# A change to a kernel

A Trainium2 kernel in raw Bass. Each change is traced through the code before it is run; then its result is given, and at the end why.

## The inputs

From the reference program:

~~~python
D_MODEL = 1024
BATCH = 1
SEQ = 512
DEPTH = 1
DEC_BATCH = 8
DEC_SEQ = 8
PAST_LEN = 4096
PAGE_SIZE = 128
N_META = 16
MLA_HEADS = 8
MLA_NOPE = 64
MLA_ROPE = 32
MLA_V = 64
MLA_KV_LORA = 256
MLA_Q_LORA = 768
MLA_SCALE = (MLA_NOPE + MLA_ROPE) ** -0.5
DSA_HEADS = 8
DSA_HEAD_DIM = 64
DSA_SCALE = DSA_HEAD_DIM ** -0.5
IDX_HEADS = 8
IDX_DIM = 64
TOPK_MAX = 256
D_FF = 2816
CONV_W = 3
ROPE_THETA = 10000.0
EPS = 1e-6
Q_BLOCK = 128
NEG_INF = -1e30
MIX_SIZES = (MLA_Q_LORA, MLA_KV_LORA, MLA_ROPE,
             DSA_HEADS * DSA_HEAD_DIM, DSA_HEADS * DSA_HEAD_DIM, DSA_HEADS * DSA_HEAD_DIM,
             IDX_HEADS * IDX_DIM, IDX_DIM, IDX_HEADS, D_MODEL, D_MODEL)
D_IN = (MLA_Q_LORA + MLA_KV_LORA + MLA_ROPE + 3 * DSA_HEADS * DSA_HEAD_DIM
        + IDX_HEADS * IDX_DIM + IDX_DIM + IDX_HEADS + 2 * D_MODEL)
kernel_name = 'mla_dsa_gated_hybrid_step'
~~~

The reference program's inputs, by name, type and shape:

~~~text
x_prompt: float32 [1, 512, 1024]
x_sample: float32 [8, 8, 1024]
cache_mla_ckv: float32 [1, 320, 128, 256]
cache_mla_kpe: float32 [1, 320, 128, 32]
cache_dsa_k: float32 [1, 320, 128, 8, 64]
cache_dsa_v: float32 [1, 320, 128, 8, 64]
cache_idx_k: float32 [1, 320, 128, 64]
state_ffn_conv: float32 [1, 8, 2, 2816]
page_table: int32 [8, 32]
meta_tokens: float32 [16, 1024]
norm1_g: float32 [1, 1024]
w_in: float32 [1, 1024, 5224]
g_q: float32 [1, 768]
g_kv: float32 [1, 256]
w_uq: float32 [1, 768, 8, 96]
w_uk: float32 [1, 256, 8, 64]
w_uv: float32 [1, 256, 8, 64]
w_br_a: float32 [1, 512, 1024]
w_br_b: float32 [1, 512, 1024]
w_o: float32 [1, 1024, 1024]
norm2_g: float32 [1, 1024]
w_ffn_g: float32 [1, 1024, 2816]
w_ffn_u: float32 [1, 1024, 2816]
ffn_conv_w: float32 [1, 3, 2816]
ffn_conv_b: float32 [1, 2816]
w_ffn_d: float32 [1, 2816, 1024]
final_g: float32 [1024]
~~~

## The kernel

This version passes the check below. Parts that the changes do not touch are left out, as marked.

~~~python
from contextlib import ExitStack
import numpy as np
import concourse.bass as bass
import concourse.mybir as mybir
F32 = mybir.dt.float32
I32 = mybir.dt.int32
U32 = mybir.dt.uint32
ACT = mybir.ActivationFunctionType
ALU = mybir.AluOpType
AX = mybir.AxisListType
D = 1024
KD = D // 128
NP = 528
# ... lines 14 to 16 left out
NS = NB * NT
H = 8
# ... lines 19 to 25 left out
NEG = -1e30
TAKEN = -3e38
DUMMY = 3e38
MLA_SCALE = 96.0 ** -0.5
DSA_SCALE = 64.0 ** -0.5
TOPK_P = 132
TOPK_S = 256
NTILE = 5
TW = [128, 128, 128, 128, 80]
NCOL = 592
LAST = 576
# ... lines 37 to 56 left out
class Signals:
# ... lines 58 to 60 left out
        self.last = Last()
    def sem(self, signal):
        name = SHARED.get(signal, signal)
        if name not in self.sems:
            self.sems[name] = self.ctx.enter_context(self.nc.semaphore(name))
        return self.sems[name]
    def tick(self, signal, *key, by=1):
        name = SHARED.get(signal, signal)
        self.count[name] = self.count.get(name, 0) + by
        assert (signal, *key) not in self.now or not key, (signal, key)
        self.now[(signal, *key)] = self.count[name]
        self.last.sem, self.last.value = self.sem(signal), self.count[name]
        return by
    def upto(self, signal, *key):
        return 1 if self.values is None else self.values[(signal, *key)]
# ... lines 76 to 82 left out
        self.mem, self.at, self.end = mem, start, end
    def take(self, *shape, dtype=F32):
        n = int(np.prod(shape))
        assert self.at + n <= self.end, ("SBUF", shape, self.at + n - self.end)
        v = self.mem[:, self.at:self.at + n]
        self.at += n
        if dtype is not F32:
            v = v.bitcast(dtype)
        if len(shape) == 2:
            v = v.rearrange("p (a b) -> p a b", a=shape[0])
        elif len(shape) == 3:
            v = v.rearrange("p (a b c) -> p a b c", a=shape[0], b=shape[1])
        elif len(shape) == 4:
            v = v.rearrange("p (a b c d) -> p a b c d", a=shape[0], b=shape[1], c=shape[2])
        return v
def token_cols(m):
    return slice(128 * m, 128 * m + TW[m])
def trunk(nc, I, O, scratch, events):
    ctx = ExitStack()
    with ctx:
        S = Signals(nc, ctx, events)
        sem, tick, upto, same, last = S.sem, S.tick, S.upto, S.same, S.last
        mem = ctx.enter_context(nc.sbuf_tensor("mem", [128, 53200], F32))
        PS = ctx.enter_context(nc.psum_tensor("PS", [128, 8, 512], F32))
        K = Region(mem, 0, 31000)
# ... lines 108 to 116 left out
        w_i = K.take(5, 8)
# ... lines 118 to 123 left out
        qT, kT, vm = K.take(H, NCOL), K.take(H, NP), K.take(5, 512)
        lent_end = K.at
        qiT, kiT = K.take(4, NCOL), K.take(NCOL)
        qb_at = K.at
        qbT, kbT, vb = K.take(4, NCOL), K.take(4, NCOL), K.take(5, 512)
# ... lines 129 to 156 left out
        ROW = HALF + NT
        pick_scores = mem[:, picks_at:picks_at + ROW]
# ... lines 159 to 171 stand in the diff
        top8_p = P.take(8)
        rows_at = P.at
        rows = P.take(5, 1024)
        q_wide = P.take(2, 512)
        prod_at = P.at
        prod = P.take(1024)
        v_sums = prod[:, 512:1024]
        dots_k = P.take(16, 64)
        sel_at = P.at
        p_sel = P.take(2, 64, 8)
        p_new = P.take(8, 64)
        s_sel = P.take(H, TOPK_S + NS)
        page, phys, hit = picked_up, picked_at, picked_at_up
        row_no = mem[:, picks_at + ROW:picks_at + ROW + 128].bitcast(U32).rearrange("p (a b) -> p a b", a=2)
        wide_tri = mem[:, tables_at:tables_at + 640]
        head_max, head_sum = P.take(8), P.take(8)
# ... lines 188 to 191 left out
        slots = [C2.take(2048) for _ in range(4)]
        slots[3:3] = [mem[:, vb_at:vb_at + 2048]]
        slots += [C.take(2048) for _ in range(3)]
# ... lines 195 to 197 left out
        row_scores = [C.take(ROW) for _ in range(2)]
# ... lines 199 to 255 left out
        banks, before = {}, {}
# ... lines 257 to 303 left out
        def load_x(sp, m):
            dst = x_all[:, m, :]
            if m == 0:
                sp.dma_start(dst[0:NM], I["meta_tokens"]).then_inc(sem(f"x_in{m}"), tick(f"x_in{m}", by=16))
# ... lines 308 to 324 left out
        def load_w(sp, name):
            w = I["w_in"][0].rearrange("(k p) n -> p k n", p=128)
            dst = w_view(name)
# ... lines 328 to 350 left out
        def act_unit(act, u):
# ... lines 352 to 355 left out
            act.wait_ge(sem("product"), upto("product", *u))
# ... lines 357 to 360 left out
            elif kind == "cq":
# ... lines 362 to 364 left out
                act.activation(junk[r, 768:1024], PS[r, b[1], 256:512], ACT.Square,
                                      accum_out=small[r, 32 + 2 * m:33 + 2 * m]).then_inc(
# ... lines 367 to 391 left out
        def act_turn(act, key):
# ... lines 393 to 395 left out
            cols = token_cols(m)
# ... lines 397 to 399 left out
            if kind in ("qi", "qb", "kb") and j == 0:
                dst = {"qi": qiT, "qb": qbT, "kb": kbT}[kind]
# ... lines 402 to 444 left out
            dve.wait_ge(sem("product"), upto("product", *u))
# ... lines 446 to 517 left out
        def pe_unit(pe, u):
# ... lines 519 to 527 left out
            cols = token_cols(m) if kind not in ("kn", "kl", "ql", "wt", "gt") else None
# ... lines 529 to 569 left out
            elif kind == "vm":
                pe.wait_ge(sem("wuv_in"), upto("wuv_in", 0))
                cols = token_cols(m) if m < 4 else slice(LAST, LAST + 16)
# ... lines 573 to 582 left out
            ins.then_inc(sem("product"), tick("product", *u))
# ... lines 584 to 611 left out
            eng.wait_ge(sem("product"), upto("product", "gt", len(gate_tiles) - 1))
# ... lines 613 to 620 left out
        def pe_sturn(pe, key, srcs, width, right=None):
# ... lines 622 to 624 left out
            bank = PS[:, sturn_bank(key), :].rearrange("p (a n) -> p a n", n=width)
# ... lines 626 to 657 left out
        def pe_index(pe):
# ... lines 659 to 673 left out
            def weigh(n):
                b, g = n
                no = index_steps.index(n)
                pe.wait_ge(sem("relued"), upto("relued", n))
                if no == 1:
                    pe.wait_ge(sem("index_new_out"), upto("index_new_out"))
                for part in range(2):
                    src = relu_i[:, 2 * (no % 2) + part, :].rearrange("p (q k) -> p q k", q=4)
                    for u in range(2):
                        for rt, r in enumerate((LO, HI)):
                            out = PS[64 * u:64 * u + 64, 4 + 2 * rt + g, 256 * part:256 * part + 256]
                            ins = pe.matmul(out.rearrange("p (q k) -> p q k", q=4), wb[r, 64 * b:64 * b + 64],
                                            src[r, :, 64 * u:64 * u + 64], start=b == 0 and part == 0,
                                            stop=b == NB - 1, skip_group_check=True)
                ins.then_inc(sem("weighed"), tick("weighed", n))
# ... lines 689 to 791 left out
            sp.dma_start(scratch["qT"], flat(qT)[0:96]).then_inc(sem("heads_stored"), tick("heads_stored", by=16))
            sp.wait_ge(sem("unit_act"), upto("unit_act", "kl", 0))
            sp.dma_start(scratch["kT"], flat(kT)[0:96]).then_inc(sem("heads_stored"), tick("heads_stored", by=16))
# ... lines 795 to 828 left out
        def pe_latent(pe):
            phase_a_done(pe)
            def turn(b, k):
                n = 4 * b + k
                pe.wait_ge(sem(f"ckv_in{n % 8}"), upto(f"ckv_in{n % 8}", n))
                slot = raw_slot(n).rearrange("p (j c) -> p j c", j=8)
                for u in range(2):
                    for f in range(2):
                        pe_sturn(pe, ("c", b, k, u, f),
                                 [slot[:, 4 * u + q, 128 * f:128 * f + 128] for q in range(4)], 128)
# ... lines 839 to 912 left out
            def close(b):
                pe.wait_ge(sem("fold_ready"), upto("fold_ready"))
                pe.wait_ge(sem("o_rows_out"), upto("o_rows_out", b))
                pe_sturn(pe, ("o", b), [o_rows[:, 128 * f:128 * f + 128] for f in range(2)], 64, right=fold)
# ... lines 917 to 928 left out
        def act_latent(act):
            phase_a_done(act)
            def exp(b):
                row = row_scores[b % 2]
                act.wait_ge(sem("neg_max"), upto("neg_max", b))
                act.activation(row, row, ACT.Exp, bias=col[:, b % 2, 0:1], accum_out=col[:, b % 2, 1:2]).then_inc(
                    sem("exped"), tick("exped", b))
# ... lines 936 to 940 left out
            def dots(b):
# ... lines 942 to 966 left out
                if b == NB - 1:
                    act.dma_start(vb[:, 0:4, :], O["new_v_p"][0, 0, 0:512].rearrange("(m p) h d -> p m (h d)", p=128)
                                  ).then_inc(sem("vb_back"), tick("vb_back", by=16))
                    act.dma_start(flat(qT)[0:96], scratch["qT"]).then_inc(sem("heads_back"), tick("heads_back", by=16))
# ... lines 971 to 974 left out
            def outputs(b):
# ... lines 976 to 981 left out
                st = col[:, b % 2, :]
                act.activation(st[:, 5:7], st[:, 0:4:2], ACT.Exp, bias=st[:, 4:5], scale=-1.0).then_inc(
                    sem("halves_exped"), tick("halves_exped", b))
            def close(b):
                act.wait_ge(sem("o_lat_done"), upto("o_lat_done", b))
                act.wait_ge(sem("sum_inverse"), upto("sum_inverse", b))
                act.activation(o_rows, PS[:, 2, 0:KVL], ACT.Copy, scale=col[:, b % 2, 10:11]).then_inc(
                    sem("o_rows_out"), tick("o_rows_out", b))
                act_sturn(act, ("o", b), o_lat[:, :, 64 * b:64 * b + 64],
                          PS[:, sturn_bank(("o", b)), 0:128].rearrange("p (a n) -> p a n", a=2))
# ... lines 992 to 997 left out
            act.copy(oT_s, PS[:, 0, 0:256].rearrange("p (a n) -> p a n", a=4)).then_inc(
# ... lines 999 to 1004 left out
        def pick(dve, link, step):
            r, k = divmod(step, 3)
            top = picked_at[:, 8 * r:8 * r + 8]
            if k == 0:
                link(dve.max(top, pick_scores))
            elif k == 1:
                dve.max_index(picked[:, 8 * r:8 * r + 8], top, pick_scores)
            else:
                link(dve.match_replace(pick_scores, top, pick_scores, TAKEN))
                same(("picks_done",), ("chain_dve",))
        FINDS = NPG + 3 + NT
        def find_rows(dve, link, i):
# ... lines 1017 to 1038 left out
            elif i == NPG + 1:
                dve.scalar_tensor_tensor(out=phys[q], in0=phys[q], scalar=float(PAGE), in1=off_f[q],
                                                op0=ALU.mult, op1=ALU.add).then_inc(
# ... lines 1042 to 1053 left out
        def dve_latent(dve, link):
            phase_a_done(dve)
            dve.memset(flat3(qpe_z), 0.0).then_inc(sem("zeroed"), tick("zeroed"))
            dve.tensor_tensor(fold, ident[:, 0:64], ident[:, 64:128], ALU.add).then_inc(
                sem("fold_ready"), tick("fold_ready"))
            def top(b):
                st = col[:, b % 2, :]
                dve.wait_ge(sem("swapped"), upto("swapped", b))
                link(dve.tensor_copy(st[:, 2:4], PS[:, 3, 0:2]))
                dve.tensor_tensor(st[:, 4:5], st[:, 0:1], st[:, 2:3], ALU.min).then_inc(
                    sem("top_ready"), tick("top_ready", b))
            def divide(b):
                st = col[:, b % 2, :]
# ... lines 1067 to 1071 left out
                dve.tensor_tensor(st[:, 10:11], st[:, 9:10], st[:, 5:6], ALU.mult).then_inc(
                    sem("sum_inverse"), tick("sum_inverse", b))
            scored_so_far = 0
            for b in range(NB):
# ... lines 1076 to 1089 left out
                dve.memset(row[NS:128, HALF:ROW], NEG)
                dve.scalar_tensor_tensor(out=row[0:64, HALF:ROW], in0=PS[0:64, 0, 0:NT],
                                                scalar=MLA_SCALE, in1=causal8[0:64], op0=ALU.mult, op1=ALU.add).then_inc(
                    sem("new_scored"), tick("new_scored", b))
                dve.wait_ge(last.sem, last.value)
# ... lines 1095 to 1097 left out
                    sem("neg_max"), tick("neg_max", b))
            top(NB - 1)
# ... lines 1100 to 1139 stand in the diff
            eng.wait_ge(sem("o_s_done"), upto("o_s_done", 0))
            eng.wait_ge(sem("o_s_out"), upto("o_s_out", 0))
# ... lines 1142 to 1166 stand in the diff
                    pe.wait_ge(sem("pturn_out"), upto("pturn_out", pturns[n - 3]))
                bank = PS[:, 4 + n % 2, :]
                at = 0
                for src in srcs:
                    k, w = src.shape
                    ins = pe.transpose(bank[0:w, at:at + k], src, ident[0:k, 0:k])
                    at += k
                ins.then_inc(sem("pturned"), tick("pturned", t))
            def tiles_of(m):
                return [(128 * k, 128) for k in range(min(m + 1, 4))] + ([(512, 16)] if m == 4 else [])
# ... lines 1177 to 1191 stand in the diff
                if kind == "b" and m == 4:
# ... lines 1193 to 1206 stand in the diff
                    pe.wait_ge(sem("o_b_out"), upto("o_b_out", g - 1))
                for p in range(4):
                    ins = pe.transpose(PS[:, 3, 128 * p:128 * p + 128], v_sums[:, 128 * p:128 * p + 128], ident)
                ins.then_inc(sem("v_turned"), tick("v_turned", g))
            def weigh_rows(x):
                q = x[0]
                g, i = q // 4, q % 4
                if q == 0:
                    for last_one in [x for x in groups_p if x[1] == 4][-2:]:
                        group_read(pe, last_one)
# ... lines 1217 to 1224 left out
                ins.then_inc(sem("v_used"), tick("v_used", q))
                if i == 0 and g:
# ... lines 1227 to 1233 stand in the diff
            act.wait_ge(sem("heads_stored"), upto("heads_stored"))
            act.dma_start(flat(kT)[0:96], scratch["kT"]).then_inc(sem("heads_back"), tick("heads_back", by=16))
            act.dma_start(mem[:, lent_end:qb_at], scratch["qi"]).then_inc(sem("qi_back"), tick("qi_back", by=16))
# ... lines 1237 to 1305 stand in the diff
                w, n = QW[g[1]], step_no[g]
# ... lines 1307 to 1312 stand in the diff
                dve.wait_ge(sem("v_turned"), upto("v_turned", g))
                dve.wait_ge(sem("o_new_out"), upto("o_new_out"))
                c = slice(4 * g, 4 * g + 4)
                for par in range(2):
                    r = slice(64 * par, 64 * par + 64)
                    ins = dve.tensor_tensor(oT_b[r, :, 512 + 4 * g:516 + 4 * g],
                                            PS[r, 3, :].rearrange("p (q n) -> p n q", q=4)[:, par:par + 103:34, :],
                                            prod[r, 0:512].rearrange("p (a b q) -> p b a q", a=4, b=2)[:, par, :, c],
                                            ALU.add)
# ... lines 1322 to 1354 stand in the diff
                else:
# ... lines 1356 to 1387 stand in the diff
        def score_rows(dve, q):
            dve.wait_ge(sem(f"rows_in{q % 5}"), upto(f"rows_in{q % 5}", "k", q))
            dve.wait_ge(sem(f"q_wide_in{q % 2}"), upto(f"q_wide_in{q % 2}", q))
            dve.wait_ge(last.sem, last.value)
# ... lines 1392 to 1394 left out
            dve.wait_ge(last.sem, last.value)
            dve.tensor_reduce(dots_k[:, :, q], rows[:, q % 5, :].rearrange("p (a d) -> p a d", d=64), AX.X, ALU.add).then_inc(
                sem("k_scored"), tick("k_scored", q))
        def sp_prompt(sp):
            phase_c_done(sp)
            wait_stored(sp, "vb")
            sp.dma_start(vb_last[0:16], O["new_v_p"][0, 0, 512:528].rearrange("l h d -> l (h d)")).then_inc(
                sem("vb_last_in"), tick("vb_last_in", by=16))
            sp.dma_start(wi_last[0:16], w_i[NS:NS + 16, 4, :]).then_inc(
                sem("wi_last_in"), tick("wi_last_in", by=16))
# ... lines 1405 to 1418 left out
        def pe_sparse(pe):
            for h in range(H):
                par = slice(64 * (h % 2), 64 * (h % 2) + 64)
# ... lines 1422 to 1447 left out
        def act_sparse(act):
            act.wait_ge(sem("sel_shifted"), upto("sel_shifted"))
            act.activation(s_sel[0:NS], s_sel[0:NS], ACT.Exp).then_inc(sem("sel_exped"), tick("sel_exped"))
# ... lines 1451 to 1456 left out
            act.copy(p_new[0:NS], PS[0:NS, 2, :].rearrange("p (h q) -> p h q", h=H)).then_inc(
# ... lines 1458 to 1460 left out
            act.copy(prod[:, 0:512], PS[:, 7, :]).then_inc(sem("o_new_out"), tick("o_new_out"))
        def dve_sparse(dve, link):
            q = slice(0, NS)
            dve.wait_ge(sem("new_dots"), upto("new_dots"))
            bias = new_bias[q].rearrange("p a b -> p (a b)").unsqueeze(1).to_broadcast([NS, 4, NS])
# ... lines 1466 to 1486 left out
        mix_no = {x: i for i, x in enumerate(mix_units)}
# ... lines 1488 to 1492 left out
        piece_no = {x: i for i, x in enumerate(pieces)}
        def piece_slot(x):
            return w_slots[:, piece_no[x] % 6, :]
        def x_rows(m):
            if m == 0:
                return [(slice(0, NM), None), (slice(NM, 128), slice(0, 128 - NM))]
            if m < 4:
                return [(slice(0, 128), slice(128 * m - NM, 128 * m + 128 - NM))]
            return [(slice(NS, NS + 16), slice(512 - NM, 512))]
# ... lines 1502 to 1509 left out
                sem(f"gates_in{i % 4}"), tick(f"gates_in{i % 4}", u, by=16))
        def sp_merge(sp):
# ... lines 1512 to 1524 stand in the diff
                    sem("w_out_in"), tick("w_out_in", by=16))
            for m in range(NTILE):
                for part, src in x_rows(m):
                    rows_in = I["meta_tokens"] if src is None else I["x_prompt"][0, src, :]
# ... lines 1529 to 1541 left out
            for i, x in enumerate(pieces):
# ... lines 1543 to 1546 left out
                if x[0] == "up":
                    kind, p = x[1]
                    src = I["w_ffn_" + kind][0].rearrange("(k p) n -> p k n", p=128)[:, :, 256 * p:256 * p + 256]
                    dst = piece_slot(x).rearrange("p (k n) -> p k n", k=KD)
                else:
# ... lines 1552 to 1555 left out
                    dst = piece_slot(x)[:, 0:512 * k].rearrange("p (k n) -> p k n", k=k)
                sp.dma_start(dst, src).then_inc(sem(f"piece_in{i % 6}"), tick(f"piece_in{i % 6}", x, by=16))
# ... lines 1558 to 1562 left out
            sp.dma_start(O["new_conv_s"][0].rearrange("b j f -> (b j) f"), conv_out[0:16]).then_inc(
                sem("final_store"), tick("final_store", by=16))
            sp.dma_start(O["new_conv_p"][0, 0], conv_out[16:18]).then_inc(
                sem("final_store"), tick("final_store", by=16))
            for m in range(NTILE):
                sp.wait_ge(sem("y_ready"), upto("y_ready", m))
                for part, dst in x_rows(m):
                    if dst is not None:
                        sp.dma_start(O["y_prompt"][0, dst, :], x2[part, m, :]).then_inc(
                            sem("final_store"), tick("final_store", by=16))
                if m == 4:
                    sp.dma_start(O["y_sample"].rearrange("b t d -> (b t) d"), x2[0:NS, m, :]).then_inc(
                        sem("final_store"), tick("final_store", by=16))
            sp.wait_ge(sem("final_store"), upto("final_store"))
# ... lines 1577 to 1583 stand in the diff
            pe.wait_ge(sem("o_b_ready"), upto("o_b_ready"))
            for i, (ft, j) in enumerate(mix_units):
                pe.wait_ge(sem(f"branch_w_in{ft // 4}"), upto(f"branch_w_in{ft // 4}"))
                if i >= 3:
                    pe.wait_ge(sem("mixed"), upto("mixed", *mix_units[i - 3]))
                w = branch_w[ft // 4][j][:, :, 128 * (ft % 4):128 * (ft % 4) + 128]
                for bank, c in zip(mix_banks(i), (slice(0, UP_A), slice(UP_A, NCOL))):
                    for k in range(4):
# ... lines 1592 to 1599 stand in the diff
                pe.wait_ge(sem("x_normed"), upto("x_normed", m))
# ... lines 1601 to 1687 left out
        def act_merge(act):
            for m in range(NTILE):
# ... lines 1690 to 1692 left out
                act.activation(x_norm[0:TW[m], m % 2, :], x2[0:TW[m], m, :], ACT.Square,
                                      accum_out=small[0:TW[m], m:m + 1]).then_inc(
# ... lines 1695 to 1697 left out
            act.copy(conv_w, PS[:, 6, 0:88]).then_inc(sem("conv_w_out"), tick("conv_w_out"))
            for f in range(NF + 1):
                if f < NF:
# ... lines 1701 to 1710 left out
                    act.copy(cs[:, :, 0:2], PS[:, 6, 0:16].rearrange("p (b j) -> p b j", b=NB)).then_inc(
# ... lines 1712 to 1717 left out
                    act.copy(cp[:, 514:530], PS[:, b + 2, 576 - UP_A:UP_B]).then_inc(
                        sem("conv_in_ready"), tick("conv_in_ready", f))
                    act.wait_ge(last.sem, last.value)
# ... lines 1721 to 1723 left out
                    act.copy(last_two[:, s2, 16:18], cp[:, 528:530]).then_inc(sem("last_two_ready"), tick("last_two_ready", f))
# ... lines 1725 to 1729 left out
                if f:
                    act.wait_ge(sem("conv_turned"), upto("conv_turned", f - 1))
                    act.copy(conv_out[0:18, 128 * (f - 1):128 * f], PS[0:18, 7, 0:128]).then_inc(
                        sem("conv_turned_out"), tick("conv_turned_out", f - 1))
            for m in range(NTILE):
                act.wait_ge(sem("y_summed"), upto("y_summed", 1, m))
                act.activation(flat(conv_sig)[0:TW[m], 0:D], x2[0:TW[m], m, :], ACT.Square,
                                      accum_out=small[0:TW[m], m:m + 1]).then_inc(
# ... lines 1738 to 1748 left out
        def mix(dve, link, ft, j):
# ... lines 1750 to 1754 left out
            to = g if j else o
# ... lines 1756 to 1843 left out
        def _(sp):
# ... lines 1845 to 1870 left out
                sp.wait_ge(sem("product"), upto("product", last, 4))
# ... lines 1872 to 1877 left out
        def _(gp):
# ... lines 1879 to 1919 left out
        def _(act):
# ... lines 1921 to 1941 left out
        def _(dve):
# ... lines 1943 to 1987 left out
        def _(pe):
            pe.wait_ge(sem("ident_in"), upto("ident_in"))
            def turn(key, srcs, name="turned"):
                if turn_before[key]:
                    p = turn_before[key]
                    pe.wait_ge(sem("h_ready"), upto("h_ready", p)) if p[0] == "h" else pe.wait_ge(sem("turned_act"), upto("turned_act", *p))
                bank = PS[:, turn_bank[key], :].rearrange("p (a n) -> p a n", a=4)
                for i, s in enumerate(srcs):
                    n, w = s.shape
                    ins = pe.transpose(bank[0:w, i, 0:n], s, ident[0:n, 0:n])
                ins.then_inc(sem(name), tick(name, *(key if name == "turned" else (key,))))
# ... lines 1999 to 2041 left out
    def link(ins):
        ins.then_inc(S.sem("chain_dve"), S.tick("chain_dve"))
        eng.wait_ge(S.last.sem, S.last.value)
# ... lines 2045 to 2053 left out
_OUTS = {
# ... lines 2055 to 2085 left out
def build(nc, arrays, events):
    I = {n: nc.dram_tensor("in_" + n, a.shape, mybir.dt.from_np(a.dtype), kind="ExternalInput").ap()
         for n, a in arrays.items()}
    O = {n: nc.dram_tensor("out_" + n, s, F32, kind="ExternalOutput").ap() for n, s in _OUTS.items()}
# ... lines 2090 to 2101 left out
~~~

## The check

Each version is built for the chip and then run in the instruction-level simulator with its race detector on. The run must end, and the outputs must be finite and agree with the reference within bounds. A version can fail by a data race, a semaphore race, a deadlock, NaN or inf, wrong values, a read of memory that it has not written, or a refusal by the build. The simulator fills memory that was never written with NaN and refuses most reads of bytes that still belong to an earlier tile. The race detector takes semaphore waits and drains, with what follows from them, as order. Queue order serves between TensorE's matmuls and transposes, except in the row-tile case below; on another engine it does not order a compute instruction's write after an earlier compute instruction's read, whatever the distance. It also counts as data races, when nothing orders them, two engines on one PSUM bank and 32-partition quadrant, reads included; two matmuls from different row tiles of one tiling mode into one bank and quadrant; and two Pool instructions in which different Q7 cores both read or both write the same 16 partitions, the cores being counted from each operand's start partition. A wait on an engine's compute instruction covers its earlier compute instructions. Most reads of SBUF or PSUM bytes last written under another tensor's name are refused, padding included.

## Change 1, to the kernel above

~~~diff
--- before.py
+++ after.py
@@ -159,13 +159,12 @@
         assert picks_at + ROW <= 53200 - TOPK_S - 64
         P = Region(mem, K.at, 53200 - TOPK_S - 64)
         oT_a, oT_b = P.take(4, NCOL), P.take(4, NCOL)
-        P.take(640)
+        P.take(368)
         score_acc = P.take(4 + NP)
         mask_s = P.take(NP)
-        probs = P.take(3, NP)
-        probs_T = P.take(2, 640)
+        probs = P.take(4, NP)
+        probs_T = P.take(4, 512)
         relu_p = P.take(2, NP)
-        o_tok = P.take(2, 512)
         vb_last = P.take(512)
         wi_last = P.take(8)
         stat = P.take(6, 4)
@@ -1100,40 +1099,41 @@
             divide(NB - 1)
         KEYS = [128, 256, 384, 512, NP]
         QW = [128, 128, 128, 128, 16]
-        groups_p = []
         TILES_P = [4, 0, 1, 2, 3]
-        before_p = {m: TILES_P[i - 1] if i else None for i, m in enumerate(TILES_P)}
-        for m in TILES_P:
-            groups_p += [("i", m, h) for h in range(H)] if m else []
-            groups_p += [(kind, m, h) for kind in ("ab" if m else "ba") for h in range(H)]
-        group_no = {g: i for i, g in enumerate(groups_p)}
-        steps_p = [g for g in groups_p if g[0] != "i"]
+        pairs_p = [(kind, m, i) for m in TILES_P for kind in ("ab" if m else "ba") for i in range(H // 2)]
+        pair_no = {x: n for n, x in enumerate(pairs_p)}
+        heads_of = lambda x: [(x[0], x[1], 2 * x[2]), (x[0], x[1], 2 * x[2] + 1)]
+        pair_of = lambda g: (g[0], g[1], g[2] // 2)
+        steps_p = [g for x in pairs_p for g in heads_of(x)]
         step_no = {g: i for i, g in enumerate(steps_p)}
-        v_cost = [{4: 0, 0: 3, 1: 5, 2: 6, 3: 8}[g[1]] for g in steps_p]
-        v_upto = [NS * sum(v_cost[:n + 1]) // sum(v_cost) for n in range(len(steps_p))]
-        v_step = {q: next(n for n in range(len(steps_p)) if v_upto[n] > q) for q in range(NS)}
-        pe_order = []
-        for n, g in enumerate(steps_p + [None] * 4):
-            if g:
-                if g[0] == "a" and g[2] == 0 and g[1]:
-                    pe_order += [("score", ("i", g[1], h)) for h in range(H)]
-                pe_order.append(("score", g))
+        v_cost = [{4: 0, 0: 3, 1: 5, 2: 6, 3: 8}[x[1]] for x in pairs_p]
+        v_upto = [NS * sum(v_cost[:n + 1]) // sum(v_cost) for n in range(len(pairs_p))]
+        v_step = {q: next(n for n in range(len(pairs_p)) if v_upto[n] > q) for q in range(NS)}
+        index_pair = {8 * t + 4 + i: ("i", TILES_P[t + 1], i) for t in range(4) if TILES_P[t + 1] for i in range(4)}
+        pe_order = [("score", ("i", TILES_P[0], i)) for i in range(4)]
+        for n, x in enumerate(pairs_p + [None] * 2):
+            if x:
+                pe_order.append(("score", x))
                 pe_order += [("v", (q,)) for q in range(NS) if v_step[q] == n]
-            if 2 <= n < len(steps_p) + 2:
-                pe_order.append(("turn", steps_p[n - 2]))
-            if 3 <= n < len(steps_p) + 3:
-                pe_order.append(("weigh", steps_p[n - 3]))
-            if n >= 4 and steps_p[n - 4][2] == H - 1:
-                pe_order.append(("close", steps_p[n - 4]))
-        pturns = [({"turn": "P", "close": "O"}[kind], g) for kind, g in pe_order if kind in ("turn", "close")]
+            if n >= 2:
+                pe_order.append(("weigh", pairs_p[n - 2]))
+            if n in index_pair:
+                pe_order.append(("score", index_pair[n]))
+            if 1 <= n < len(pairs_p) + 1:
+                pe_order += [("turn", g) for g in heads_of(pairs_p[n - 1])]
+        groups_p = [g for what, x in pe_order if what == "score" for g in heads_of(x)]
+        banks_p, bank_before = {}, {}
+        for n, g in enumerate(groups_p):
+            banks_p[g] = [2 * (n % 2), 2 * (n % 2) + 1] if g[1] == 4 else [(0, 2, 7)[n % 3]]
+            bank_before[g] = [e for e in (next((e for e in groups_p[n - 1::-1] if b in banks_p[e]), None)
+                                          for b in banks_p[g]) if e] if n else []
+        pturns = [("P", g) for what, g in pe_order if what == "turn"]
         pturn_no = {t: i + 1 for i, t in enumerate(pturns)}
         def q_cols(m):
             return slice(128 * m, 128 * m + 128) if m < 4 else slice(LAST, LAST + 16)
         def scores_at(g):
-            n = 2 * (group_no[g] % 2)
-            if g[1] < 4:
-                return PS[:, n, :]
-            return PS[:, n:n + 2, :].rearrange("p a b -> p (a b)")
+            b = banks_p[g]
+            return PS[:, b[0], :] if len(b) == 1 else PS[:, b[0]:b[0] + 2, :].rearrange("p a b -> p (a b)")
         def group_read(eng, g):
             eng.wait_ge(sem("relu_p_done" if g[0] == "i" else "masked"), upto("relu_p_done" if g[0] == "i" else "masked", g))
         def phase_c_done(eng):
@@ -1142,25 +1142,32 @@
             eng.wait_ge(sem("picks_done"), upto("picks_done"))
         def pe_prompt(pe):
             phase_c_done(pe)
-            def score(g):
-                kind, m, h = g
-                n = group_no[g]
-                if n >= 2:
-                    group_read(pe, groups_p[n - 2])
-                out = scores_at(g)[0:QW[m]]
-                par = slice(64 * (h % 2), 64 * (h % 2) + 64)
+            def score(x):
+                kind, m, i = x
+                cols = [(slice(0, min(KEYS[m], 512)),) * 2]
+                if m == 4:
+                    last_col = 512 if kind == "a" else LAST
+                    cols.append((slice(512, NP), slice(last_col, last_col + 16)))
                 if kind == "i":
                     pe.wait_ge(sem("qi_back"), upto("qi_back"))
-                    q, keys, last_col = qiT[par, h // 2, q_cols(m)], kiT[par], LAST
-                elif kind == "b":
-                    q, keys, last_col = qbT[par, h // 2, q_cols(m)], kbT[par, h // 2], LAST
-                else:
+                elif kind == "a":
                     pe.wait_ge(sem("heads_back"), upto("heads_back"))
-                    q, keys, last_col = qT[0:96, h, q_cols(m)], kT[0:96, h], 512
-                ins = pe.matmul(out[:, 0:min(KEYS[m], 512)], q, keys[:, 0:min(KEYS[m], 512)], start=True, stop=True)
-                if m == 4:
-                    ins = pe.matmul(out[:, 512:NP], q, keys[:, last_col:last_col + 16], start=True, stop=True)
-                ins.then_inc(sem("scored_p"), tick("scored_p", g))
+                for g in heads_of(x):
+                    for e in bank_before[g]:
+                        group_read(pe, e)
+                for to, key_cols in cols:
+                    for g in heads_of(x):
+                        h = g[2]
+                        par = slice(64 * (h % 2), 64 * (h % 2) + 64)
+                        if kind == "i":
+                            q, keys = qiT[par, h // 2, q_cols(m)], kiT[par]
+                        elif kind == "b":
+                            q, keys = qbT[par, h // 2, q_cols(m)], kbT[par, h // 2]
+                        else:
+                            q, keys = qT[0:96, h, q_cols(m)], kT[0:96, h]
+                        ins = pe.matmul(scores_at(g)[0:QW[m], to], q, keys[:, key_cols], start=True, stop=True)
+                        if to.stop == KEYS[m]:
+                            ins.then_inc(sem("scored_p"), tick("scored_p", g))
             def turn(t, srcs):
                 n = pturn_no[t]
                 if n >= 3:
@@ -1177,15 +1184,15 @@
             def turn_probs(g):
                 kind, m, h = g
                 w, n = QW[m], step_no[g]
-                pe.wait_ge(sem("exped_p"), upto("exped_p", g))
-                turn(("P", g), [probs[0:w, n % 3, a:a + k] for a, k in tiles_of(m)])
-            def weigh(g):
-                kind, m, h = g
-                w, n = QW[m], step_no[g]
+                pe.wait_ge(sem("normed_" + kind), upto("normed_" + kind, g))
+                turn(("P", g), [probs[0:w, n % 4, a:a + k] for a, k in tiles_of(m)])
+            def weigh(x):
+                kind, m, i = x
+                w, n = QW[m], pair_no[x]
                 tiles = tiles_of(m)
-                pe.wait_ge(sem("pturn_out"), upto("pturn_out", ("P", g)))
-                if n >= 2:
-                    pe.wait_ge(sem("o_out"), upto("o_out", steps_p[n - 2]))
+                pe.wait_ge(sem("pturn_out"), upto("pturn_out", ("P", heads_of(x)[1])))
+                if n >= 4:
+                    pe.wait_ge(sem("o_out"), upto("o_out", pairs_p[n - 4]))
                 v = vm if kind == "a" else vb
                 if kind == "b":
                     pe.wait_ge(sem("vb_back"), upto("vb_back"))
@@ -1193,14 +1200,13 @@
                     pe.wait_ge(sem("vb_last_in"), upto("vb_last_in"))
                 for k, (a, rows_k) in enumerate(tiles):
                     vk = v[0:rows_k, k, :] if kind == "a" or k < 4 else vb_last[0:16]
-                    ins = pe.matmul(PS[0:w, 6 + n % 2, 0:64], probs_T[0:rows_k, n % 2, k * w:k * w + w],
-                                    vk[:, 64 * h:64 * h + 64], start=k == 0, stop=k == len(tiles) - 1)
-                ins.then_inc(sem("o_done"), tick("o_done", g))
-            def close(g):
-                pe.wait_ge(sem("o_out"), upto("o_out", g))
-                w = QW[g[1]]
-                o = o_tok[0:w, 0 if g[0] == "a" else 1, :]
-                turn(("O", g), [o[:, 128 * i:128 * i + 128] for i in range(4)])
+                    for j, g in enumerate(heads_of(x)):
+                        h = g[2]
+                        ins = pe.matmul(PS[64 * j:64 * j + 64, 6, 128 * (n % 4):128 * (n % 4) + w],
+                                        vk[:, 64 * h:64 * h + 64],
+                                        probs_T[0:rows_k, step_no[g] % 4, k * w:k * w + w],
+                                        start=k == 0, stop=k == len(tiles) - 1)
+                ins.then_inc(sem("o_done"), tick("o_done", x))
             def turn_v(g):
                 pe.wait_ge(sem("v_sums_out"), upto("v_sums_out", g))
                 if g:
@@ -1227,7 +1233,7 @@
                     turn_v(g - 1)
             pe_sparse(pe)
             for kind, g in pe_order:
-                {"score": score, "turn": turn_probs, "weigh": weigh, "close": close, "v": weigh_rows}[kind](g)
+                {"score": score, "turn": turn_probs, "weigh": weigh, "v": weigh_rows}[kind](g)
             turn_v(NS // 4 - 1)
         def act_prompt(act):
             act.wait_ge(sem("o_lat_done"), upto("o_lat_done", NB - 1))
@@ -1237,69 +1243,74 @@
             phase_c_done(act)
             act.copy(oT_a[:, :, 512:512 + NS], oT_s)
             act_sparse(act)
+            def relu(g):
+                kind, m, h = g
+                w = QW[m]
+                act.wait_ge(sem("scored_p"), upto("scored_p", g))
+                last_i = {1: 4, 2: 1, 3: 2}.get(m)
+                if h >= 2 or last_i:
+                    act.wait_ge(sem("acc_done"), upto("acc_done", ("i", m, h - 2) if h >= 2 else ("i", last_i, 6 + h)))
+                act.activation(relu_p[0:w, h % 2, 0:KEYS[m]], scores_at(g)[0:w, 0:KEYS[m]], ACT.Relu,
+                                      scale=0.125).then_inc(
+                    sem("relu_p_done"), tick("relu_p_done", g))
+            def exp(g):
+                kind, m, h = g
+                w, n = QW[m], step_no[g]
+                act.wait_ge(sem("masked"), upto("masked", g))
+                st = stat[0:w, n % 6, :]
+                act.activation(probs[0:w, n % 4, 0:KEYS[m]], probs[0:w, n % 4, 0:KEYS[m]], ACT.Exp,
+                                      bias=st[:, 0:1], scale=-1.0, accum_out=st[:, 2:3]).then_inc(
+                    sem("exped_p"), tick("exped_p", g))
+            def norm(g):
+                kind, m, h = g
+                w, n = QW[m], step_no[g]
+                act.wait_ge(sem("inverted_p"), upto("inverted_p", g))
+                act.activation(probs[0:w, n % 4, 0:KEYS[m]], probs[0:w, n % 4, 0:KEYS[m]], ACT.Copy,
+                                      scale=stat[0:w, n % 6, 3:4]).then_inc(
+                    sem("normed_a"), tick("normed_a", g))
             def out(g):
                 kind, m, h = g
                 w, n = QW[m], step_no[g]
                 t = ("P", g)
                 act.wait_ge(sem("pturned"), upto("pturned", t))
-                if n >= 2:
-                    act.wait_ge(sem("o_done"), upto("o_done", steps_p[n - 2]))
+                if n >= 4:
+                    act.wait_ge(sem("o_done"), upto("o_done", pair_of(steps_p[n - 4])))
                 bank = PS[:, 4 + pturn_no[t] % 2, :]
                 full = min(m + 1, 4) * w
-                ins = act.copy(probs_T[:, n % 2, 0:full], bank[:, 0:full])
+                ins = act.copy(probs_T[:, n % 4, 0:full], bank[:, 0:full])
                 if m == 4:
-                    ins = act.copy(probs_T[0:16, n % 2, full:full + w], bank[0:16, full:full + w])
+                    ins = act.copy(probs_T[0:16, n % 4, full:full + w], bank[0:16, full:full + w])
                 ins.then_inc(sem("pturn_out"), tick("pturn_out", t))
-            def outputs_out(g):
-                kind, m, h = g
-                w, t = QW[m], ("O", g)
-                act.wait_ge(sem("pturned"), upto("pturned", t))
-                dst = oT_a if kind == "a" else oT_b
-                act.copy(dst[:, :, q_cols(m)], PS[:, 4 + pturn_no[t] % 2, 0:4 * w]
-                                .rearrange("p (a n) -> p a n", a=4)).then_inc(
-                    sem("pturn_out"), tick("pturn_out", t))
-            for what, g in pe_order:
-                if what == "v":
-                    q = g[0]
-                    if q % 4 == 3:
+            def output_out(x):
+                kind, m, i = x
+                w, n = QW[m], pair_no[x]
+                act.wait_ge(sem("o_done"), upto("o_done", x))
+                act.copy((oT_a if kind == "a" else oT_b)[:, i, q_cols(m)],
+                                PS[:, 6, 128 * (n % 4):128 * (n % 4) + w]).then_inc(
+                    sem("o_out"), tick("o_out", x))
+            for n in range(4):
+                for g in heads_of(("i", TILES_P[0], n)):
+                    relu(g)
+            for n, x in enumerate(pairs_p + [None] * 2):
+                if x:
+                    for g in heads_of(x):
+                        exp(g)
+                    for q in [q for q in range(3, NS, 4) if v_step[q] == n]:
                         act.wait_ge(sem("v_used"), upto("v_used", q))
                         if q > 4:
                             act.wait_ge(sem("v_turned"), upto("v_turned", q // 4 - 1))
                         act.copy(v_sums, PS[:, 1, :]).then_inc(sem("v_sums_out"), tick("v_sums_out", q // 4))
-                    continue
-                kind, m, h = g
-                w = QW[m]
-                if what == "turn":
-                    out(g)
-                    continue
-                if what == "close":
-                    outputs_out(g)
-                    continue
-                if what == "weigh":
-                    n = step_no[g]
-                    act.wait_ge(sem("inverted_p"), upto("inverted_p", g))
-                    act.wait_ge(sem("o_done"), upto("o_done", g))
-                    if h == 0 and before_p[m] is not None:
-                        act.wait_ge(sem("pturned"), upto("pturned", ("O", (kind, before_p[m], H - 1))))
-                    act.activation(o_tok[0:w, 0 if kind == "a" else 1, 64 * h:64 * h + 64],
-                                          PS[0:w, 6 + n % 2, 0:64], ACT.Copy, scale=stat[0:w, n % 6, 3:4]).then_inc(
-                        sem("o_out"), tick("o_out", g))
-                    continue
-                if kind == "i":
-                    act.wait_ge(sem("scored_p"), upto("scored_p", g))
-                    last_i = {1: 4, 2: 1, 3: 2}.get(m)
-                    if h >= 2 or last_i:
-                        act.wait_ge(sem("acc_done"), upto("acc_done", ("i", m, h - 2) if h >= 2 else ("i", last_i, 6 + h)))
-                    act.activation(relu_p[0:w, h % 2, 0:KEYS[m]], scores_at(g)[0:w, 0:KEYS[m]], ACT.Relu,
-                                          scale=0.125).then_inc(
-                        sem("relu_p_done"), tick("relu_p_done", g))
-                    continue
-                n = step_no[g]
-                act.wait_ge(sem("masked"), upto("masked", g))
-                st = stat[0:w, n % 6, :]
-                act.activation(probs[0:w, n % 3, 0:KEYS[m]], probs[0:w, n % 3, 0:KEYS[m]], ACT.Exp,
-                                      bias=st[:, 0:1], scale=-1.0, accum_out=st[:, 2:3]).then_inc(
-                    sem("exped_p"), tick("exped_p", g))
+                if n >= 2:
+                    output_out(pairs_p[n - 2])
+                if n in index_pair:
+                    for g in heads_of(index_pair[n]):
+                        relu(g)
+                if 1 <= n < len(pairs_p) + 1:
+                    for g in heads_of(pairs_p[n - 1]):
+                        out(g)
+                if x and x[0] == "a":
+                    for g in heads_of(x):
+                        norm(g)
         def dve_prompt(dve, link):
             phase_c_done(dve)
             def invert(g):
@@ -1307,6 +1318,11 @@
                 st = stat[0:w, n % 6, :]
                 dve.wait_ge(sem("exped_p"), upto("exped_p", g))
                 dve.reciprocal(st[:, 3:4], st[:, 2:3]).then_inc(sem("inverted_p"), tick("inverted_p", g))
+                if g[0] == "b":
+                    dve.wait_ge(sem("inverted_p"), upto("inverted_p", g))
+                    p = probs[0:w, n % 4, 0:KEYS[g[1]]]
+                    dve.tensor_scalar(p, p, st[:, 3:4], None, ALU.mult).then_inc(
+                        sem("normed_b"), tick("normed_b", g))
             dve_sparse(dve, link)
             added = 0
             def add_rows(g):
@@ -1322,33 +1338,31 @@
                 ins.then_inc(sem("o_b_out"), tick("o_b_out", g))
             dve.wait_ge(sem("mask_in"), upto("mask_in"))
             dve.memset(score_acc[:, 0:4], DUMMY)
-            for g in groups_p:
+            def sum_index(g):
                 kind, m, h = g
                 w, keys = QW[m], KEYS[m]
-                if kind == "i":
-                    if m == 4:
-                        dve.wait_ge(sem("wi_last_in"), upto("wi_last_in"))
-                    weight = w_i[0:w, m, h:h + 1] if m < 4 else wi_last[0:16, h:h + 1]
-                    acc = score_acc[0:w, 4:4 + keys]
-                    dve.wait_ge(sem("relu_p_done"), upto("relu_p_done", g))
+                if m == 4:
+                    dve.wait_ge(sem("wi_last_in"), upto("wi_last_in"))
+                weight = w_i[0:w, m, h:h + 1] if m < 4 else wi_last[0:16, h:h + 1]
+                acc = score_acc[0:w, 4:4 + keys]
+                dve.wait_ge(sem("relu_p_done"), upto("relu_p_done", g))
+                dve.wait_ge(last.sem, last.value)
+                r = relu_p[0:w, h % 2, 0:keys]
+                if h == 0:
+                    ins = dve.tensor_scalar(acc, r, weight, None, ALU.mult)
+                else:
+                    ins = dve.scalar_tensor_tensor(out=acc, in0=r, scalar=weight, in1=acc, op0=ALU.mult,
+                                                   op1=ALU.add)
+                ins.then_inc(sem("acc_done"), tick("acc_done", g))
+                if h == H - 1:
                     dve.wait_ge(last.sem, last.value)
-                    r = relu_p[0:w, h % 2, 0:keys]
-                    if h == 0:
-                        ins = dve.tensor_scalar(acc, r, weight, None, ALU.mult)
-                    else:
-                        ins = dve.scalar_tensor_tensor(out=acc, in0=r, scalar=weight, in1=acc, op0=ALU.mult,
-                                                       op1=ALU.add)
-                    ins.then_inc(sem("acc_done"), tick("acc_done", g))
-                    if h == H - 1:
-                        dve.wait_ge(last.sem, last.value)
-                        d = min(128 * m, 512)
-                        link(dve.memset(score_acc[0:w, 0:4], DUMMY))
-                        link(dve.tensor_tensor(acc[:, d:keys], acc[:, d:keys], wide_tri[0:w, 512:512 + keys - d],
-                                               ALU.add))
-                    continue
-                n = step_no[g]
-                p = probs[0:w, n % 3, 0:keys]
-                st = stat[0:w, n % 6, :]
+                    d = min(128 * m, 512)
+                    link(dve.memset(score_acc[0:w, 0:4], DUMMY))
+                    link(dve.tensor_tensor(acc[:, d:keys], acc[:, d:keys], wide_tri[0:w, 512:512 + keys - d],
+                                           ALU.add))
+            def mask_scores(g):
+                kind, m, h = g
+                w, keys, n = QW[m], KEYS[m], step_no[g]
                 if kind == "a" or m == 0:
                     d = 512 - min(128 * m, 512)
                     mask = wide_tri[0:w, d:d + keys]
@@ -1356,32 +1370,44 @@
                     mask = mask_s[0:w, 0:keys]
                 scale = -MLA_SCALE if kind == "a" else -DSA_SCALE
                 dve.wait_ge(sem("scored_p"), upto("scored_p", g))
-                if n >= 6:
-                    dve.wait_ge(sem("o_out"), upto("o_out", steps_p[n - 6]))
-                if n >= 3:
-                    dve.wait_ge(sem("pturned"), upto("pturned", ("P", steps_p[n - 3])))
-                dve.tensor_tensor_reduce(p, scores_at(g)[0:w, 0:keys], mask, scale, -NEG, ALU.add, ALU.min,
-                                                st[:, 0:1]).then_inc(
+                if n >= 4:
+                    dve.wait_ge(sem("pturned"), upto("pturned", ("P", steps_p[n - 4])))
+                dve.tensor_tensor_reduce(probs[0:w, n % 4, 0:keys], scores_at(g)[0:w, 0:keys], mask, scale, -NEG,
+                                                ALU.add, ALU.min, stat[0:w, n % 6, 0:1]).then_inc(
                     sem("masked"), tick("masked", g))
-                if kind == "a" and m:
-                    rounds = TOPK_P // 8 + 1
-                    all_s = score_acc[0:w, 0:4 + keys]
-                    for _ in range(rounds * h // H, rounds * (h + 1) // H):
-                        link(dve.max(top8_p[0:w], all_s))
-                        link(dve.match_replace(all_s, top8_p[0:w], all_s, TAKEN))
-                    if h == H - 1:
-                        link(dve.tensor_scalar(mask_s[0:w, 0:keys], score_acc[0:w, 4:4 + keys], -2e38, NEG,
-                                               ALU.is_gt, ALU.mult))
-                        d = min(128 * m, 512)
-                        link(dve.tensor_tensor(mask_s[0:w, d:keys], mask_s[0:w, d:keys],
-                                               wide_tri[0:w, 512:512 + keys - d], ALU.add))
-                if n >= 2:
-                    invert(steps_p[n - 2])
+            def pick(g):
+                kind, m, h = g
+                w, keys = QW[m], KEYS[m]
+                rounds = TOPK_P // 8 + 1
+                all_s = score_acc[0:w, 0:4 + keys]
+                for _ in range(rounds * h // H, rounds * (h + 1) // H):
+                    link(dve.max(top8_p[0:w], all_s))
+                    link(dve.match_replace(all_s, top8_p[0:w], all_s, TAKEN))
+                if h == H - 1:
+                    link(dve.tensor_scalar(mask_s[0:w, 0:keys], score_acc[0:w, 4:4 + keys], -2e38, NEG,
+                                           ALU.is_gt, ALU.mult))
+                    d = min(128 * m, 512)
+                    link(dve.tensor_tensor(mask_s[0:w, d:keys], mask_s[0:w, d:keys],
+                                           wide_tri[0:w, 512:512 + keys - d], ALU.add))
+            for n in range(4):
+                for g in heads_of(("i", TILES_P[0], n)):
+                    sum_index(g)
+            for n, x in enumerate(pairs_p):
+                picking = x[0] == "a" and x[1]
+                for g in heads_of(x):
+                    mask_scores(g)
+                if picking:
+                    pick(heads_of(x)[0])
+                if n in index_pair:
+                    for g in heads_of(index_pair[n]):
+                        sum_index(g)
+                for g in heads_of(x):
+                    invert(g)
+                if picking:
+                    pick(heads_of(x)[1])
                 while 4 * added + 4 < NS and v_step[4 * added + 4] < n:
                     add_rows(added)
                     added += 1
-            for g in steps_p[-2:]:
-                invert(g)
             for g in range(added, NS // 4):
                 add_rows(g)
             same(("o_b_ready",), ("o_b_out", NS // 4 - 1))
@@ -1512,13 +1538,13 @@
             br = [I[x][0].rearrange("(k p) n -> p k n", p=128) for x in ("w_br_a", "w_br_b")]
             for u in mix_units[0:4]:
                 load_back(sp, u)
-            sp.wait_ge(sem("o_done"), upto("o_done", ("a", 3, H - 1)))
+            sp.wait_ge(sem("o_done"), upto("o_done", ("a", 3, H // 2 - 1)))
             for n in range(2):
                 for i in range(2):
                     sp.dma_start(branch_w[n][i], br[i][:, :, 512 * n:512 * n + 512]).then_inc(
                         sem(f"branch_w_in{n}"), tick(f"branch_w_in{n}", by=16))
             sp.wait_ge(sem("o_b_ready"), upto("o_b_ready"))
-            sp.wait_ge(sem("o_out"), upto("o_out", steps_p[-1]))
+            sp.wait_ge(sem("o_out"), upto("o_out", pairs_p[-1]))
             for n in range(2):
                 sp.dma_start(w_out[:, n], I["w_o"][0].rearrange("(k p) n -> p k n", p=128)
                                     [:, :, 512 * n:512 * n + 512]).then_inc(
@@ -1577,7 +1603,7 @@
         def mix_banks(i):
             return 2 * (i % 3), 2 * (i % 3) + 1
         def pe_merge(pe):
-            for g in groups_p[-2:]:
+            for g in groups_p[-3:]:
                 group_read(pe, g)
             for t in pturns[-2:]:
                 pe.wait_ge(sem("pturn_out"), upto("pturn_out", t))
@@ -1592,8 +1618,7 @@
                         ins = pe.matmul(PS[:, bank, 0:c.stop - c.start], w[:, k, :], (oT_a, oT_b)[j][:, k, c],
                                         start=k == 0, stop=k == 3)
                 ins.then_inc(sem("branch_dots"), tick("branch_dots", ft, j))
-            for g in steps_p[-2:]:
-                pe.wait_ge(sem("o_out"), upto("o_out", g))
+            pe.wait_ge(sem("o_out"), upto("o_out", pairs_p[-1]))
             pe.wait_ge(sem("mixed"), upto("mixed", *mix_units[-1]))
             pe.wait_ge(sem("w_out_in"), upto("w_out_in"))
             def h2_turn(m):
~~~

### Trace

1. The hunks in the diff's order.
- Layout: the skip `P.take(640)` becomes 368, `probs` 3 to 4 rows, `probs_T` 2x640 to 4x512, `o_tok` is gone.
- Order tables: `pairs_p`, `index_pair`, `pe_order`, `banks_p`, `bank_before`; `pturns` loses its "O" entries.
- `score(x)` issues two heads interleaved; banks 0-3 for m = 4, else 0, 2, 7.
- `turn_probs` waits `normed_a`/`normed_b`; `weigh` writes transposed outputs into bank 6; `close` is gone.
- ACT: `relu`, `exp`, `norm`, `out`, `output_out`, the last writing `oT_a`/`oT_b` with semaphore `o_out`.
- DVE: `invert` scales b heads; `sum_index`, `mask_scores` and `pick` in a new loop.
- `sp_merge`: pair keys for `o_done` and `o_out`.
- `pe_merge`: `groups_p[-3:]`, and one `o_out` wait after the mix loop.

2. Layout in words: -272 + 528 + 768 - 1024 = 0, so `vb_last`, `rows` and all after keep their addresses. `score_acc` through `relu_p` move within the span. Does the shorter skip expose live data, such as `wide_tri` at `tables_at`? The definition of `tables_at` is left out, so this stays open and carries no verdict.

3. Order tables. Pairs 0-7 are m = 4, 8-15 m = 0, 16-23 m = 1, 24-31 m = 2, 32-39 m = 3. `index_pair` holds 12-15 (m = 1), 20-23 (m = 2) and 28-31 (m = 3). Picking for m = 1 occupies pairs 16-19, so `sum_index` for m = 2 at pair 20 finds `score_acc` free. The m = 4 index comes first.

4. Score banks. Groups 0-23 are m = 4 and alternate banks 0-1 and 2-3. Group 24 takes bank 0 and waits for group 22; 25 takes bank 2 and waits for 23; 26 takes bank 7 with no predecessor. Is bank 7 still held by `act.copy(prod[:, 0:512], PS[:, 7, :])`? PE has by then waited on `pturn_out` in `weigh(pairs_p[0])`, a later ACT instruction, which covers it. Groups n and n-3 use opposite row halves in one bank, but `group_read` of n-3 stands between. The m = 4 increment comes only at `to.stop == KEYS[m]`, 528, after both columns pieces.

5. Bank 6. `weigh` writes partitions 0-63 and 64-127, columns 128*(n%4). The Trainium skill, on PSUM, says a starting matmul clears bits over a bank for the quadrants it writes, without clearing data; the two heads are in different quadrants, and other columns hold finished groups. Can PE write while ACT reads another column of the bank? `weigh` of pair n waits `pturn_out` of pair n's second head. ACT issues that in iteration n+1 after `output_out(pairs_p[n - 1])`, so the read is finished.

The product is v.T @ probs.T: feature 64*j + d on partitions, tokens on columns, which fits `oT[:, i, q_cols(m)]`.

6. Probs and stat. Step n overwrites `probs[n % 4]` after `pturned` of step n-4, whose PE wait was on the normalised value. For b, DVE waits its own `inverted_p` before `tensor_scalar`; for a, ACT waits `inverted_p`, which itself followed `exped_p`. `stat` slot n%6 is reused after `pturned` of n-4 and, for column 3, after `exped_p` of n, which follows ACT's older `norm`. No gap. The m = 4 tail in `probs_T` is columns 64-80 and m = 3 fills exactly 512.

7. Deadlock. Does `turn_v(g)` on PE wait for an `add_rows` that sits behind a later PE score? `v_upto` is 4c//11 over the running cost c. `v_step` for q = 0, 4, 8, ... is 8, 12, 16, 18, 20, 22, 24, 26, 28, 30, 32, 33, 34, 36, 37, 38. `turn_v(8)` at PE iteration 30 needs `o_b_out(7)`, produced at DVE iteration 29, whose index scores PE issued in iteration 29. `turn_v(10)` at iteration 33 needs `o_b_out(9)` at the end of DVE iteration 33, which has no index pair and needs only `exped_p` of pair 33; ACT does that before its v copy. At the end `turn_v(15)` needs `o_b_out(14)`, from DVE iteration 39. In a middle trip, PE's turn of n-1 needs `normed` of n-1, whose DVE and ACT predecessors need only PE iteration n-1. No cycle shows.

8. The end of the loops on ACT. `for n, x in enumerate(pairs_p + [None] * 2)`: at n = 40 ACT does `output_out(pairs_p[38])`, then `out` for both heads of pair 39, incrementing `pturn_out`. At n = 41 it does `output_out(pairs_p[39])`, that is ("b", 3, 3): it waits `o_done` and writes `oT_b[:, 3, 384:512]`, incrementing `o_out`.

9. Who reads that? `pe_merge` waits: `group_read` of `groups_p[-3:]` (DVE `masked`); `pturn_out` of `pturns[-2:]`; `o_b_ready`; then, per unit, `branch_w_in`. Then it reads `(oT_a, oT_b)[j][:, k, c]` for k up to 3. In the old code the last entry of `pturns` was ("O", ("b", 3, 7)), whose `pturn_out` was the copy into `oT_b` itself. Now `pturns[-2:]` are the P turns of b, m = 3, heads 6 and 7. Their copies precede `output_out(pairs_p[39])` on ACT, so the wait covers pair 38 but not pair 39.

10. Does another wait cover it?
- `o_b_ready` equals `o_b_out` of group 15. Its `add_rows` waits `v_turned` (PE) and `o_new_out` (early ACT). Neither follows ACT's last `o_out`.
- `branch_w_in0` and `branch_w_in1` come from DMAs issued after `o_done` of ("a", 3, 3), before SP's waits on `o_b_ready` and `o_out`.
- PE's own `o_done` for pair 39 precedes the ACT copy; it orders nothing after it.
- `mixed` is waited only for i >= 3. Gates of the first four units are loaded before SP's `o_out` wait; a unit loaded after it could order PE only from about unit 7.
- `pe.wait_ge(sem("o_out"), upto("o_out", pairs_p[-1]))` stands after the mix loop, too late.

11. Does an early unit have j = 1? The list `mix_units` is left out. Both branches' weights for one half share one `branch_w_in{n}`, and `to = g if j else o` pairs the two branches, which points to j alternating, so that unit 1 reads `oT_b`. Its two slices together span all NCOL columns, hence 384:512 too. ACT's write and PE's read of k = 3 are then unordered: a data race, whether or not the timing makes the values stale.

12. Weighing. Banks, slots and loop order close. The skip of 368 stays unresolved. The dropped edge in step 9 is met on every schedule, since the detector needs an order and none is printed: the read of `oT_b` in the branch matmuls against the last `output_out`. The forecast is a data race on SBUF.

Verdict before the run: it fails with a data race (chance of passing: 8 in 100).

### Result

The version failed with a data race.

~~~text
RaceCondition: Single-core race (core 0)
READ(mem) without proper synchronization with prior op WRITE(mem) which is Activation instruction #799, but this READ is only synchronized with Activation instructions through #798.
Prior Instruction I-3389 : ACT TensorCopy wait:S[o_done]>=40 out=[dt.float32@mem_set+32167:[[53200, 128], [1, 128]]] in=[dt.float32@PS_set+3456:[[4096, 128], [1, 128]]]  update:S[o_out]++1
Current Instruction I-12280 :  PE Matmult out=[dt.float32@PS_set+1536:[[4096, 128], [1, 216]]] in=[dt.float32@mem_set+32159:[[53200, 128], [1, 216]], dt.float32@mem_set+5879:[[53200, 128], [1, 128]]] start_tensor_calc=False stop_tensor_calc=True tile_size=(128, 128) tile_position=(0, 0)  update:S[product]++1
~~~

## Trying a fix

Steps 9 to 11 found it. ACT #799, waiting for `o_done` 40, writes column 384 of `oT_b[:, 3]`; PE's unit 1, in bank 3, reads 216 columns from 376. The `pturn_out` wait reaches #798. Moving PE's `o_out` wait before the mix loop supplies the order.

~~~diff
--- before.py
+++ after.py
@@ -1609,4 +1609,5 @@
                 pe.wait_ge(sem("pturn_out"), upto("pturn_out", t))
             pe.wait_ge(sem("o_b_ready"), upto("o_b_ready"))
+            pe.wait_ge(sem("o_out"), upto("o_out", pairs_p[-1]))
             for i, (ft, j) in enumerate(mix_units):
                 pe.wait_ge(sem(f"branch_w_in{ft // 4}"), upto(f"branch_w_in{ft // 4}"))
@@ -1619,5 +1620,4 @@
                                         start=k == 0, stop=k == 3)
                 ins.then_inc(sem("branch_dots"), tick("branch_dots", ft, j))
-            pe.wait_ge(sem("o_out"), upto("o_out", pairs_p[-1]))
             pe.wait_ge(sem("mixed"), upto("mixed", *mix_units[-1]))
             pe.wait_ge(sem("w_out_in"), upto("w_out_in"))
~~~

Every branch matmul now follows ACT's last `output_out`, whose only wait is on `o_done` from an earlier PE instruction, so no cycle arises. The wait changes no count and still precedes the later bank 6 work. The remaining risk is a fault that this race hid, in the shorter skip before `score_acc` or in merge code that is left out; the message shows neither, so a pass is likely. Chance of passing: 87 in 100.

The patched version passed the check.

The run confirms that the moved wait removes the reported race and that nothing hidden fails the check; the patched version was not run on a chip. The patch cures the fault and keeps the change. Units reading only `oT_a` also wait for it, as they waited for the last copy into `oT_b` before the change; for this race it could stand before the first unit with j = 1. "PE's unit 1" is likely, not shown: bank 3 also fits units 4 and 7, and `mix_units` is left out.

## Why change 1 failed

The deciding rule is the check's: a read on one engine needs a wait that follows the other engine's write. The Trainium skill's architecture page agrees that engines synchronize only through semaphores. Before the change `pturns[-2:]` ended in ("O", ("b", 3, 7)), whose `pturn_out` was the copy into `oT_b` itself. On a chip the matmul could read stale `oT_b`; whether timing would show it is not run.

The trace in hindsight. The forecast was right, by the true cause. Step 9 decided it: the wait "covers pair 38 but not pair 39".

Two side claims are false. Step 4, "Groups n and n-3 use opposite row halves", fails for kind "a", which reads `qT[0:96, h, ...]`; `group_read` protects it anyway. Step 7, "needs only `exped_p` of pair 33", omits `scored_p`, `pturned` of pair 31's heads and `v_turned` of 9; no cycle follows.

Step 2 was left open over the left-out `tables_at`, step 10's "about unit 7" was a guess, and step 11 inferred the order of the left-out `mix_units`. The message confirms that a matmul reading `oT_b` was hit. The patched version, with the same layout and loops, passed, which settles steps 2 and 7 in the simulator.

To carry over. When a change removes a step from a list whose last entries serve as a completion wait, find what the new last entries cover, and check that each later reader on another engine is still ordered after the final write, by that wait or by another.
